# A change to a kernel

A Trainium2 kernel in raw Bass. Each change is traced through the code before it is run; then its result is given, and at the end why.

## The inputs

From the reference program:

~~~python
D_MODEL = 1024
BATCH = 1
SEQ = 2048
DEPTH = 1
N_META = 16
D_SSM = D_MODEL // 2
D_POOL = D_MODEL - D_SSM
SSM_GROUP = 16
SSM_GROUPS = D_SSM // SSM_GROUP
SSM_STATE = 64
POOL_WINDOWS = (2, 4, 8, 16)
POOL_GROUPS = len(POOL_WINDOWS)
POOL_GROUP_DIM = D_POOL // POOL_GROUPS
D_FF = ((8 * D_MODEL // 3 + 255) // 256) * 256
STEP_MIN = 1e-3
STEP_MAX = 1e-1
EPS = 1e-6
_first_inputs = first_inputs
_narrow_inputs = first_inputs
CHUNK = 64
D_MIX = D_MODEL
D_ATT = D_MIX // 2
N_ATT_HEADS = 8
ATT_HEAD_DIM = D_ATT // N_ATT_HEADS
LEFT_CHUNKS = 8
BAND = (LEFT_CHUNKS + 1) * CHUNK
REL_CLIP = 128
D_GLA_V = D_MIX - D_ATT
N_GLA_HEADS = 4
D_GLA_K = D_GLA_V // 2
GLA_HEAD_K = D_GLA_K // N_GLA_HEADS
GLA_HEAD_V = D_GLA_V // N_GLA_HEADS
GLA_LOW_RANK = 16
GLA_TAU = 16.0
D_PLE = 256
LN_EPS = 1e-5
RMS_EPS = 1e-6
DEEPNORM_ALPHA = (2.0 * DEPTH) ** 0.25
DEEPNORM_BETA = (8.0 * DEPTH) ** -0.25
D_IN_PROJ = 4 * D_ATT + 2 * D_GLA_K + 2 * D_GLA_V + GLA_LOW_RANK
def setup_inputs(seed=0):
    out = dict(first_inputs(seed))
    for name, value in second_inputs(seed + 1).items():
        if name != "x":
            out[name + "_2"] = value
    return out
def setup_inputs(seed=0):
    import zlib
    import numpy as np
    out = dict(_drawn_inputs(seed))
    spreads = {}
    factors = {}
    for name, (base, spread) in spreads.items():
        noise = np.random.default_rng([zlib.crc32(name.encode()), seed]).standard_normal(out[name].shape)
        drawn = base * np.exp(spread * noise) if base else spread * noise
        out[name] = __import__('jax').numpy.asarray(drawn.astype(out[name].dtype))
    for name, factor in factors.items():
        out[name] = (out[name] * factor).astype(out[name].dtype)
    return out
~~~

## The kernel

This version passes the check below. Parts that the changes do not touch are left out, as marked.

~~~python
import math
from contextlib import ExitStack
import numpy as np
import concourse.bass as bass
from concourse import mybir
F32 = mybir.dt.float32
F32R = mybir.dt.float32r
U32 = mybir.dt.uint32
ALU = mybir.AluOpType
ACT = mybir.ActivationFunctionType
P = 128
D = 1024
KT = D // P
TOK = 2048
META = 16
NT = TOK // P
CH = 8
NCH = (TOK + META) // CH
MCH = META // CH
G, H, PS = 32, 16, 64
NQ = G // 2
W5 = 512
DFF = 2816
NJ = DFF // P
HALF = TOK // 2
HT = HALF // P
NWIN = 4
EPS = 1e-6
LN_EPS = 1e-5
BAND_T = 5
BAND_W = BAND_T * P
NHEAD = 8
AD = 64
# ... lines 34 to 46 left out
    def up(self):
        self.n += 1
        return self.sem, self.by
class Core:
    def __init__(self, nc, ctx, t):
# ... lines 52 to 54 left out
        self.banks = [ctx.enter_context(nc.psum_tensor(f"bank{i}", [P, 2, W5], F32))
# ... lines 56 to 67 left out
    def events(self, engine, n):
        return [self.event(engine) for _ in range(n)]
    def loads(self, n, queue="sp"):
        return [self.event(queue, 16) for _ in range(n)]
    def stage(self, **programs):
        with self.nc.Block() as block:
            for engine in ("sync", "gpsimd", "scalar", "vector", "tensor"):
                if engine in programs:
                    {"sync": block.sync, "gpsimd": block.gpsimd, "scalar": block.scalar,
                     "vector": block.vector, "tensor": block.tensor}[engine](programs[engine])
        for kind, s in self.held:
            self.idle.setdefault(kind, []).append((s.sem, s.base + s.n * s.by))
        self.held = []
    def sb(self, stack, name, shape, dt=F32, side=None):
        n = self.names[name] = self.names.get(name, 0) + 1
        return stack.enter_context(self.nc.sbuf_tensor(
            name if n == 1 else f"{name}_{n}", shape, dt, side=side))
# ... lines 85 to 87 left out
    def bank(self, i):
        return self.banks[i // 2][:, i % 2, :]
# ... lines 90 to 105 left out
def spread(ap, n):
    return bass.AP(tensor=ap.tensor, offset=ap.offset, ap=[list(x) for x in ap.ap] + [[0, n]])
def low_part(e, lo, src, hi):
    return e.tensor_tensor(lo, src, hi.bitcast(F32), ALU.subtract)
def row_source(c, name, n=D):
    rows = c.t["rows"]
# ... lines 112 to 144 left out
def input_projection(c, u_grp, vT):
    t, bank, ident = c.t, c.bank, c.ident
# ... lines 147 to 149 left out
    with ExitStack() as st:
# ... lines 151 to 203 left out
        def gpsimd(e):
            e.memset(ident[:, :], 0.0).then_inc(*ident_made.up())
            e.wait_ge(*ident_made(1))
            e.affine_select(out=ident[:, :], in_=ident[:, :], compare_op=ALU.not_equal, fill=1.0,
                            base=0, pattern=[[-1, P]], channel_multiplier=1).then_inc(
                *ident_made.up())
            e.wait_ge(*ext_made(2))
            e.dma_start(ext_d[:, :], ext[:, :]).then_inc(*ext_st.up())
            e.wait_ge(*ext_st(1))
            e.dma_start(c.skew[:, :, :], bass.AP(
                tensor=ext_d[:, :].tensor, offset=0,
                ap=[[EXT, NHEAD], [0, P], [1, EXT]])).then_inc(*skew_st.up())
            e.wait_ge(*u_out(1))
            e.dma_start(c.u_meta[:, :], um[0:META, :]).then_inc(*um_st.up())
        def scalar(e):
# ... lines 219 to 240 left out
            for n in range(1, n_all + 1):
# ... lines 242 to 248 left out
                dst, src = um[:, :], bank(2 + 2 * (m % 2))
                if r >= 0:
                    dst = u_grp[:, r // CH, :, r % CH, :]
                    src = src.rearrange("p (g h) -> p g h", h=H)
# ... lines 253 to 255 left out
        def vector(e):
# ... lines 257 to 279 left out
            for n in range(1, n_all + 2):
# ... lines 281 to 296 left out
                if n >= 2:
                    m, r = n - 2, tiles[n - 2]
                    src = bank(6 + m % 2).rearrange("p (j c) -> p j c", j=NWIN)
                    if r < 0:
                        dst, src = vT[:, :, 0:META], src[:, :, 0:META]
                    else:
                        lo = META + (r // CH) * HALF + r % CH
                        dst = vT[:, :, lo:lo + CH * (P - 1) + 1:CH]
# ... lines 305 to 345 left out
        c.stage(sync=sync, gpsimd=gpsimd, scalar=scalar, vector=vector, tensor=tensor)
# ... lines 347 to 359 left out
def ssm_tables(c, tab):
    t, bank, ident = c.t, c.bank, c.ident
    TW = 64
    with ExitStack() as st:
        W = [c.sb(st, f"W{x}", [P, NQ, CH, H]) for x in "ri"]
# ... lines 365 to 386 left out
        def complex_product(tt, outr, outi, xr, xi, yr, yi, tmps_, done=None):
# ... lines 388 to 468 left out
        def vector(e):
# ... lines 470 to 474 left out
            def ready():
# ... lines 476 to 547 left out
        def tensor(e):
            e.wait_ge(*v_made(1))
            for g0 in range(0, G, 8):
# ... lines 551 to 553 left out
                for side in range(2):
                    rows = slice(PS * side, PS * (side + 1))
# ... lines 556 to 571 left out
def ssm_run(c, tab, u_grp, g_tok):
    bank, ident = c.bank, c.ident
    NX1, NS = NCH - 1, NCH - MCH
    with ExitStack() as st:
# ... lines 576 to 579 left out
        S = c.sb(st, "S_ring", [P, 3, 2, NS])
# ... lines 581 to 586 left out
        def gpsimd(e):
            for q in range(NQ):
                i, j = q % 2, q % 3
                c2, s2 = tab["Tc"][:, q, MCH:NCH], tab["Ts"][:, q, MCH:NCH]
                Rr, Ri = R[:, i, 0, 1:NX1], R[:, i, 1, 1:NX1]
                e.wait_ge(*scanned(2 * q + 2))
                if q:
                    e.wait_ge(*s_sum(2 * q))
                for k, (a, b) in enumerate(((Rr, c2), (Ri, s2), (Rr, s2), (Ri, c2))):
                    if k:
                        e.wait_ge(*s_mult(4 * q + k))
                    e.tensor_tensor(zz[:, k, 0:NS], a, b, ALU.mult).then_inc(*s_mult.up())
                e.wait_ge(*s_mult(4 * q + 4))
                if q >= 3:
                    e.wait_ge(*y_mm(q - 2))
                e.tensor_tensor(S[:, j, 0, :], zz[:, 0, :], zz[:, 1, :], ALU.subtract).then_inc(
                    *s_sum.up())
                e.wait_ge(*s_sum(2 * q + 1))
                e.tensor_tensor(S[:, j, 1, :], zz[:, 2, :], zz[:, 3, :], ALU.add).then_inc(
                    *s_sum.up())
        def scalar(e):
            for q in range(NQ + 3):
# ... lines 609 to 621 left out
                if q >= 3:
                    m = q - 3
                    src = bank(1).rearrange("p (g b s h) -> p g b s h", g=2, b=2, s=CH)
# ... lines 625 to 629 left out
        def vector(e):
            for q in range(NQ):
                i, j = q % 2, q % 3
                if q >= 3:
                    e.wait_ge(*y_mm(q - 2))
                e.tensor_copy(U[:, j, :, 0:MCH], um8[:, :, 2 * q:2 * q + 2].rearrange(
                    "p c g -> p g c")).then_inc(*u_meta.up())
                xr, xi = bank(2 + 2 * i)[:, 0:NX1], bank(3 + 2 * i)[:, 0:NX1]
                tc, ts = tab["Tc"][:, q, 1:NCH], tab["Ts"][:, q, 1:NCH]
                z_ = [z[:, k, 0:NX1] for k in range(4)]
                e.wait_ge(*x_mm(q + 1))
                for k, (a, b) in enumerate(((xr, tc), (xi, ts), (xi, tc), (xr, ts))):
                    e.tensor_tensor(z_[k], a, b, ALU.mult).then_inc(*z_mult.up())
                e.wait_ge(*z_mult(4 * q + 2))
                e.tensor_tensor(z_[0], z_[0], z_[1], ALU.add).then_inc(*z_sum.up())
                e.wait_ge(*z_mult(4 * q + 4))
                e.tensor_tensor(z_[2], z_[2], z_[3], ALU.subtract).then_inc(*z_sum.up())
                rho = bass.AP(tensor=tab["rho"][:, :].tensor, offset=tab["rho"][:, q:q + 1].offset,
                              ap=[list(tab["rho"][:, q:q + 1].ap[0]), [0, NX1]])
                e.wait_ge(*z_sum(2 * q + 2))
                if q >= 2:
                    e.wait_ge(*s_mult(4 * (q - 2) + 4))
                for k in range(2):
                    e.tensor_tensor_scan(R[:, i, k, 0:NX1], rho, z_[2 * k], 0.0, ALU.mult,
                                         ALU.add).then_inc(*scanned.up())
        def tensor(e):
            for q in range(NQ + 3):
# ... lines 657 to 672 left out
                if 2 <= q < NQ + 2:
# ... lines 674 to 678 left out
                    for g in range(2):
                        o, rows = bank(6 + g)[:, 0:NS], slice(PS * g, PS * (g + 1))
# ... lines 681 to 694 left out
        c.stage(gpsimd=gpsimd, scalar=scalar, vector=vector, tensor=tensor)
def gate_and_pool(c, g_tok, vT, yT):
    t, bank, ident = c.t, c.bank, c.ident
    L = META + TOK
    with ExitStack() as st:
# ... lines 700 to 713 left out
        def scalar(e):
            for n in range(17):
                k, m = divmod(n, 4)
                if n < 16:
# ... lines 718 to 721 left out
                    dst = yT[:, 4 + k, :].rearrange("d (b s p) -> d b p s", b=2, s=CH)[
# ... lines 723 to 795 left out
        c.stage(sync=sync, scalar=scalar, vector=vector, tensor=tensor)
def w_out_stage(c, yT):
    t, bank = c.t, c.bank
    NX, NB = 3, 7
    with ExitStack() as st:
# ... lines 801 to 835 left out
        def gpsimd(e):
            e.memset(ones[:, :], 1.0).then_inc(*ones_made.up())
        def scalar(e):
            def split_y(n):
                i, src = n % 2, yT[:, :, n * P:(n + 1) * P]
# ... lines 841 to 869 left out
        def vector(e):
            def split_y(n):
                i, src = n % 2, yT[:, :, n * P:(n + 1) * P]
# ... lines 873 to 953 left out
        c.stage(sync=sync, gpsimd=gpsimd, scalar=scalar, vector=vector, tensor=tensor)
class Leaving:
# ... lines 956 to 966 left out
    def events(self):
        c = self.c
        self.h_sq, self.h_root, self.h_n = c.events("act", 3)
        (self.h_gf, self.h_st, self.h_mv, self.h_eps, self.h_var, self.h_rl, self.h_shift,
         self.h_b) = c.events("dve", 8)
        self.h_g, = c.events("pool", 1)
        self.h2_st = c.loads(HT)
    def scalar(self, e, group, ready=None):
# ... lines 975 to 989 left out
    def vector(self, e, group, rows_in):
# ... lines 991 to 1011 left out
        e.reciprocal(self.rl[:, ts_], ss).then_inc(*self.h_rl.up())
# ... lines 1013 to 1015 left out
    def gpsimd(self, e, group):
        acc = self.acc
        for i in range(4 * group, 4 * group + 4):
            e.wait_ge(*self.h_n(i + 1))
            e.tensor_tensor(acc[:, i, :], acc[:, i, :], self.lg[:, :], ALU.mult).then_inc(
                *self.h_g.up())
# ... lines 1022 to 1031 left out
def feed_forward(c, leave, acc):
    t, bank, banks, ident = c.t, c.bank, c.banks, c.ident
    LAST = 2 * NJ - 1
    with ExitStack() as st:
# ... lines 1036 to 1049 left out
        up = t["w_up"][0].rearrange("(k p) f -> p k f", p=P)
# ... lines 1051 to 1054 left out
        scaled, n_low, gu_low, d_low, mult, f_low, added = c.events("dve", 7)
# ... lines 1056 to 1111 left out
        def gpsimd(e):
            leave.gpsimd(e, 0)
            leave.gpsimd(e, 1)
        def scalar(e):
            def turn(half, i):
                for g in range(2):
                    e.wait_ge(*z_turned(16 * half + 2 * i + g + 1))
                    e.activation(n_hi[:, 4 * g:4 * g + 4, i * P:(i + 1) * P],
                                 bank(2 * (i % 2) + g).rearrange("p (j c) -> p j c", j=4),
                                 ACT.Copy).then_inc(*n_high.up())
            def split_gate_up(J):
# ... lines 1123 to 1125 left out
                e.activation(wg_hi[:, J % 2], wst[:, 0:2], ACT.Copy).then_inc(*gu_high.up())
            def split_down(J):
# ... lines 1128 to 1130 left out
                e.activation(wd_hi[:, :], wst[:, 2, :], ACT.Copy).then_inc(*d_high.up())
            def gate_up(J, nh):
# ... lines 1133 to 1139 left out
                e.activation(f_hi[:, J % 2, nh * W5:(nh + 1) * W5], ff[:, nh, :],
                             ACT.Copy).then_inc(*f_high.up())
# ... lines 1142 to 1158 left out
        def vector(e):
            def scale(half, i):
# ... lines 1161 to 1164 left out
                e.scalar_tensor_tensor(z[:, x, :], z[:, x, :], c.rs2[:, r:r + 1], g2[:, :],
                                       ALU.mult, ALU.mult).then_inc(*scaled.up())
# ... lines 1167 to 1173 left out
            def split_gate_up(J):
                e.wait_ge(*gu_high(J + 1))
                low_part(e, wg_lo[:, J % 2], wst[:, 0:2], wg_hi[:, J % 2]).then_inc(*gu_low.up())
            def split_down(J):
                e.wait_ge(*d_high(J + 1))
                low_part(e, wd_lo[:, :], wst[:, 2, :], wd_hi[:, :]).then_inc(*d_low.up())
            def gate_up(J, nh):
# ... lines 1181 to 1186 left out
                low_part(e, f_lo[:, J % 2, cs], ff[:, nh, :], f_hi[:, J % 2, cs]).then_inc(
# ... lines 1188 to 1228 left out
        def tensor(e):
            def turn(half, i):
                e.wait_ge(*scaled(8 * half + i + 1))
# ... lines 1232 to 1255 left out
            def down(J, m):
                i, d, rows = J % 2, pair_of(J, m), slice(m * P, (m + 1) * P)
# ... lines 1258 to 1286 left out
        c.stage(sync=sync, gpsimd=gpsimd, scalar=scalar, vector=vector, tensor=tensor)
BLOCKS = (("v", 1024, W5, "tok"), ("k", 512, W5, "T"), ("q", 0, W5, "T"), ("ag", 1536, W5, "tok"),
          ("gqk", 2048, W5, "T"), ("gv", 2560, W5, "tok"), ("glr", 3584, 16, "T"),
          ("gg", 3072, W5, "tok"))
def project(c, leave):
    t, bank, ident = c.t, c.bank, c.ident
    p = {name: c.scratch("p_" + name, [w, TOK] if kind == "T" else [TOK, w])
         for name, _, w, kind in BLOCKS}
    nb = len(BLOCKS)
    runs = [(half, b) for half in range(2) for b in range(nb)]
    with ExitStack() as st:
# ... lines 1298 to 1334 left out
        def sync(e):
            for what, *at in order():
                if what == "weights":
                    n, = at
                    _, c0, w, _ = BLOCKS[runs[n][1]]
                    for piece in range(4):
                        x, k = piece % 2, 4 * n + piece
                        if k >= 2:
                            e.wait_ge(*w_low(k - 1))
                        e.dma_start(wst[:, x, :, 0:w], wv[:, 2 * piece:2 * piece + 2, c0:c0 + w]
                                    ).then_inc(*w_in[x].up())
                elif what == "leave":
                    leave.store(e, 1, at[0])
                elif what == "tile":
# ... lines 1349 to 1358 left out
        def gpsimd(e):
            for what, *at in order():
                if what == "normalise":
                    leave.gpsimd(e, at[0])
                elif what == "product":
                    n, m = at
                    cnt = behind[n] + m
                    half, b = runs[n]
                    name, _, w, kind = BLOCKS[b]
                    rows = min(w, P) if kind == "T" else P
                    if kind == "tok":
                        dst = p[name][half * HALF + m * P:half * HALF + (m + 1) * P, :]
                    else:
                        cc, t0 = m // 2, half * HALF + m % 2 * W5
                        dst = p[name][cc * P:cc * P + rows, t0:t0 + W5]
                    e.wait_ge(*out(cnt + 1))
                    e.dma_start(dst, o_sb[0:rows, cnt % 4, :]).then_inc(*out_st[cnt % 4].up())
        def scalar(e):
            for what, *at in order():
                if what == "weights":
                    n, = at
                    w = BLOCKS[runs[n][1]][2]
                    for piece in range(4):
                        x, ks = piece % 2, slice(2 * piece, 2 * piece + 2)
                        e.wait_ge(*w_in[x](2 * n + piece // 2 + 1))
                        if n >= 2 and piece == 0:
                            e.wait_ge(*product(behind[n - 1]))
                        e.activation(w_hi[:, n % 2, ks, 0:w], wst[:, x, :, 0:w],
                                     ACT.Copy).then_inc(*w_high.up())
                elif what == "normalise":
                    leave.scalar(e, at[0])
                elif what == "tile":
                    half, i = at
                    for g in range(2):
                        e.wait_ge(*h_turned(16 * half + 2 * i + g + 1))
                        e.activation(hT_hi[:, 4 * g:4 * g + 4, i * P:(i + 1) * P],
                                     bank(6 + g).rearrange("p (j c) -> p j c", j=4),
                                     ACT.Copy).then_inc(*h_high.up())
                elif what == "product":
                    n, m = at
                    cnt = behind[n] + m
                    name, _, w, kind = BLOCKS[runs[n][1]]
                    rows = min(w, P) if kind == "T" else P
# ... lines 1402 to 1405 left out
                    e.activation(o_sb[0:rows, cnt % 4, :], bank(cnt % 6)[0:rows, :],
                                 ACT.Silu if name in ("ag", "gg") else ACT.Copy,
                                 scale=scale).then_inc(*out.up())
        def vector(e):
            for what, *at in order():
                if what == "weights":
                    n, = at
                    w = BLOCKS[runs[n][1]][2]
                    for piece in range(4):
                        ks = slice(2 * piece, 2 * piece + 2)
                        e.wait_ge(*w_high(4 * n + piece + 1))
                        low_part(e, w_lo[:, n % 2, ks, 0:w], wst[:, piece % 2, :, 0:w],
                                 w_hi[:, n % 2, ks, 0:w]).then_inc(*w_low.up())
                elif what == "normalise":
                    leave.vector(e, at[0], None)
                elif what == "leave":
                    leave.shift_out(e, at[0])
                elif what == "tile":
                    half, i = at
                    for g in range(2):
                        ks, cs = slice(4 * g, 4 * g + 4), slice(i * P, (i + 1) * P)
                        e.wait_ge(*h_high(16 * half + 2 * i + g + 1))
                        low_part(e, hT_lo[:, ks, cs], bank(6 + g).rearrange("p (j c) -> p j c", j=4),
                                 hT_hi[:, ks, cs]).then_inc(*h_low.up())
        def tensor(e):
            for what, *at in order():
                if what == "tile":
# ... lines 1433 to 1441 left out
                elif what == "product":
# ... lines 1443 to 1445 left out
                    _, _, w, kind = BLOCKS[b]
# ... lines 1447 to 1452 left out
                    if kind == "tok":
                        ms = slice(m * P, (m + 1) * P)
                        done = contraction(
                            e, bank(cnt % 6), [(hT_hi[:, k, ms], hT_lo[:, k, ms]) for k in range(KT)],
                            [(w_hi[:, i, k, :], w_lo[:, i, k, :]) for k in range(KT)])
                    else:
                        cs, ts_ = (slice(x * y, (x + 1) * y) for x, y in ((m // 2, P), (m % 2, W5)))
                        done = contraction(
                            e, bank(cnt % 6), [(w_hi[:, i, k, cs], w_lo[:, i, k, cs])
                                               for k in range(KT)],
                            [(hT_hi[:, k, ts_], hT_lo[:, k, ts_]) for k in range(KT)])
                    done.then_inc(*product.up())
        c.stage(sync=sync, gpsimd=gpsimd, scalar=scalar, vector=vector, tensor=tensor)
    return p
def band_attention(c, p):
    bank, banks, ident = c.bank, c.banks, c.ident
    c.mix = mix = c.scratch("mix", [TOK, D])
    with ExitStack() as st:
        bias = c.sb(st, "bias", [P, NHEAD, BAND_W])
        q_src = c.sb(st, "q_src", [P, TOK])
        k_src = c.sb(st, "k_src", [P, TOK])
        q_st = c.sb(st, "q_stack", [P, 2, TOK], F32R)
        k_hi = c.sb(st, "k_hi", [P, 2, TOK], F32R)
        k_lo = c.sb(st, "k_lo", [P, 2, TOK], F32R)
        v_src = c.sb(st, "v_src", [P, NT, 2, AD])
        v_hl = c.sb(st, "v_hl", [P, 2, NT, 2, 2, AD], F32R)
        ag = c.sb(st, "ag_sb", [P, 2, NT, P])
        S = c.sb(st, "S_sb", [P, 3, BAND_W])
        E = c.sb(st, "E_sb", [P, 3, BAND_W])
# ... lines 1482 to 1494 stand in the diff
        def geometry(u):
            h, qt = units[u]
            nk = min(qt + 1, BAND_T)
# ... lines 1498 to 1513 stand in the diff
                            *src_in.up())
# ... lines 1515 to 1526 stand in the diff
                e.dma_start(bias[:, h:h + n, :], bass.AP(
                    tensor=c.skew[:, :, :].tensor, offset=P - 1 + h * P * EXT,
                    ap=[[EXT - 1, P], [P * EXT, n], [1, BAND_W]])).then_inc(*bias_in[h].up())
# ... lines 1530 to 1571 stand in the diff
                    e.wait_ge(*maxed(m + 1))
                    if m >= 3:
                        e.wait_ge(*E_turned(m - 2))
                    e.activation(E[:, m % 3, 0:W], S[:, m % 3, 0:W], ACT.Exp, scale=-1.0,
                                 bias=mx[:, m % 8, 0:1],
                                 accum_out=mx[:, m % 8, 1:2]).then_inc(*exped.up())
                if 2 <= u < n_units + 2:
                    m = u - 2
                    W = geometry(m)[4]
                    e.wait_ge(*E_turned(m + 1))
                    if m >= 3:
# ... lines 1583 to 1617 stand in the diff
                    e.wait_ge(*ET_high(m + 1))
                    low_part(e, ET_lo[:, m % 3, 0:W], joined(banks[1 + m % 2], W),
                             ET_hi[:, m % 3, 0:W]).then_inc(*ET_low.up())
                if u < n_units:
                    h, qt, nk, k0, W = geometry(u)
                    if qt == 0:
                        e.wait_ge(*ends(2 if h == 0 else 4))
                    e.wait_ge(*scored(u + 1))
                    if u >= 3:
                        e.wait_ge(*exped(u - 2))
# ... lines 1628 to 1663 stand in the diff
                        w = min(x + W5, W) - x
                        ks = slice(k0 * P + x, k0 * P + x + w)
                        for part, kk in enumerate((k_lo, k_hi)):
                            done = e.matmul(banks[0][:, x // W5, 0:w],
                                            q_st[:, i, qt * P:(qt + 1) * P], kk[:, i, ks],
                                            start=part == 0, stop=part == 1)
                    done.then_inc(*scored.up())
                if 2 <= u < n_units + 2:
                    m = u - 2
                    nk, pb = geometry(m)[2], banks[1 + m % 2]
                    e.wait_ge(*exped(m + 1))
                    if m >= 2:
                        e.wait_ge(*ET_low(m - 1))
                    for j in range(nk):
# ... lines 1678 to 1701 stand in the diff
    NC = TOK // C
    UT = 4
    UC = UT * P // C
    NU = NT // UT
    NA, NS = 3, 6
    mix = c.mix
    units = [(hp, n) for hp in range(2) for n in range(NU)]
    nu, nt = len(units), len(units) * UT
    sc = 1.0 / 16.0
    with ExitStack() as st:
        q, k, L, eL, eN, qf, tmp = (c.sb(st, n, [P, 2, W5]) for n in (
            "gq", "gk", "gL", "eL", "eN", "q_fwd", "g_tmp"))
        reset = c.sb(st, "reset", [P, W5])
        lend = c.sb(st, "lend", [P, 2, UC])
        dec = c.sb(st, "dec", [P, 2, UC])
        v = c.sb(st, "gv_sb", [P, 2, UT, 2 * P])
        gate = c.sb(st, "gg_sb", [P, 2, UT, 2 * P])
        raw = c.sb(st, "o_raw", [P, 2, UT, 2 * P])
        lr_ = c.sb(st, "glr_sb", [16, TOK])
        gw = c.sb(st, "w_gg", [16, 2 * P])
        mask = c.sb(st, "tri", [P, C])
        logs = c.sb(st, "log_sig", [P, 2, TOK])
        lgt = c.sb(st, "g_logit", [P, 2, TOK])
        att = c.sb(st, "g_att", [P, NA, 2, C])
# ... lines 1726 to 1732 left out
        qk_in, v_in, gg_in, w_in, gla_st = (c.loads(2) for _ in range(5))
# ... lines 1734 to 1739 left out
        def at(u):
            hp, n = units[u]
# ... lines 1742 to 1748 left out
        def sync(e):
            def fetch(u):
                hp, n, i = at(u)
                ts_, vs = slice(n * W5, (n + 1) * W5), slice(hp * 2 * P, (hp + 1) * 2 * P)
# ... lines 1753 to 1757 left out
                e.dma_start(v[:, i, :, :], p["gv"][ts_, vs].rearrange("(m p) c -> p m c", p=P)
                            ).then_inc(*v_in[i].up())
# ... lines 1760 to 1771 left out
            for m in range(nt + 2):
                u, m_ = divmod(m, UT)
# ... lines 1774 to 1785 left out
        def gpsimd(e):
            def gates(u):
                hp, n, i = at(u)
                if u == 0:
                    e.wait_ge(*gain_in(1))
                e.wait_ge(*gg_in[i](u // 2 + 1))
                for hh in range(2):
                    o_ = slice(hh * P, (hh + 1) * P)
                    g_ = gn[:, hp * 2 * P + hh * P:hp * 2 * P + (hh + 1) * P]
                    g_ = bass.AP(tensor=g_.tensor, offset=g_.offset,
                                 ap=[list(g_.ap[0]), [0, UT], [1, P]])
                    e.tensor_tensor(gate[:, i, :, o_], gate[:, i, :, o_], g_, ALU.mult).then_inc(
                        *gated.up())
            e.memset(reset[:, :], 1.0).then_inc(*consts.up())
            e.wait_ge(*consts(1))
            e.memset(reset[:, 0:W5:C], 0.0).then_inc(*consts.up())
            e.memset(mask[:, :], 1.0).then_inc(*consts.up())
            for x in range(2):
                e.wait_ge(*consts(3 + x))
                e.affine_select(out=mask[C * x:C * (x + 1), :], in_=mask[C * x:C * (x + 1), :],
                                compare_op=ALU.is_ge, fill=0.0, base=0, pattern=[[1, C]],
                                channel_multiplier=-1).then_inc(*consts.up())
            e.wait_ge(*consts(5))
            for u in range(nu):
                gates(u)
        def scalar(e):
# ... lines 1812 to 1835 left out
            for m in range(nt + 2):
                u, m_ = divmod(m, UT)
                if m < nt:
                    y, ay = m % 2, m % NA
                    for hh in range(2):
# ... lines 1841 to 1843 left out
                        e.activation(att[:, ay, hh, :], bank(((0, 1), (2, 5))[y][hh])[:, C:2 * C],
                                     ACT.Copy).then_inc(*anti.up())
# ... lines 1846 to 1848 left out
                    e.activation(kdT[:, y, :], bank(7)[:, 0:P], ACT.Copy).then_inc(*kdT_out.up())
# ... lines 1850 to 1867 left out
                if kt is not None:
                    pair, k_ = (out_w, kt) if kt < KT else (ple_w, kt - KT)
                    e.wait_ge(*w_in[kt % 2](kt // 2 + 1))
                    e.activation(pair[0][:, k_, :], w_st[:, kt % 2, :], ACT.Copy).then_inc(
                        *w_high.up())
        def vector(e):
# ... lines 1874 to 1877 left out
            def sums(u):
# ... lines 1879 to 1889 left out
                e.tensor_tensor(tmp[:, i, :].rearrange("p (n c) -> p n c", c=C),
                                spread(lend[:, i, :], C),
# ... lines 1892 to 1924 left out
            def finish(u):
# ... lines 1926 to 1930 left out
                e.reciprocal(ssq[:, i], ssq[:, i]).then_inc(*rstd.up())
# ... lines 1932 to 1946 left out
            for m in range(nt + 2):
# ... lines 1948 to 1973 left out
                if kt is not None:
                    pair, k_ = (out_w, kt) if kt < KT else (ple_w, kt - KT)
                    e.wait_ge(*w_high(kt + 1))
                    low_part(e, pair[1][:, k_, :], w_st[:, kt % 2, :], pair[0][:, k_, :]).then_inc(
                        *w_low.up())
        def tensor(e):
# ... lines 1980 to 1985 left out
            for m in range(nt + 2):
# ... lines 1987 to 2009 left out
                if 1 <= m <= nt:
# ... lines 2011 to 2013 left out
                    if w % UT == 0:
                        e.wait_ge(*v_in[i](w // UT // 2 + 1))
# ... lines 2016 to 2050 left out
        c.stage(sync=sync, gpsimd=gpsimd, scalar=scalar, vector=vector, tensor=tensor)
def output_block(c, out_w, ple_w):
    t, bank, ident = c.t, c.bank, c.ident
    KP = 2
    NR = 4
    with ExitStack() as st:
# ... lines 2057 to 2079 left out
        scaled, shifted = c.events("pool", 2)
        m_turned, r_turned, p_turned, wo_mm, ple_mm, gate_mm = c.events("pe", 6)
        def sync(e):
            def fetch(n):
                rows, x = slice(n * P, (n + 1) * P), n % NR
                if n >= 2:
                    e.wait_ge(*m_turned(2 * (n - 2) + 2))
                e.dma_start(mix[:, n % 2, :], c.mix[rows, :]).then_inc(*mix_in[n % 2].up())
# ... lines 2088 to 2091 left out
                e.dma_start(r[:, x, :], c.h2[rows, :]).then_inc(*r_in[x].up())
                if n >= 3:
                    e.wait_ge(*p_turned(n - 2))
                e.dma_start(pin[:, n % 3, :], t["p_2"][0, 0, rows, :]).then_inc(*p_in[n % 3].up())
# ... lines 2096 to 2114 left out
        def gpsimd(e):
            e.wait_ge(*rows_in(3))
            for n in range(NT):
                x = n % NR
                e.wait_ge(*normed(n + 1))
                e.tensor_tensor(r[:, x, :], r[:, x, :], lg[:, :], ALU.mult).then_inc(*scaled.up())
                e.wait_ge(*scaled(n + 1))
                e.tensor_tensor(r[:, x, :], r[:, x, :], lb[:, :], ALU.add).then_inc(*shifted.up())
        def scalar(e):
            def half_high(dst, b, turned, n, g_, done):
                e.wait_ge(*turned(2 * n + g_ + 1))
                e.activation(dst[:, 4 * g_:4 * g_ + 4, :], bank(b).rearrange("p (j c) -> p j c", j=4),
                             ACT.Copy).then_inc(*done.up())
            for g_ in range(2):
                half_high(x_hi, 4 + g_, m_turned, 0, g_, m_high)
            for k in range(KT):
                e.wait_ge(*w_in[k % 2](k // 2 + 1))
                e.activation(g_hi[:, k, :], r[:, 2 + k % 2, :], ACT.Copy).then_inc(*w_high.up())
            for n in range(NT + 1):
                if n >= 1:
# ... lines 2135 to 2137 left out
                    e.activation(p_hi[:, :, :], bank(2)[:, 0:KP * P].rearrange(
                        "p (j c) -> p j c", j=KP), ACT.Copy).then_inc(*p_high.up())
# ... lines 2140 to 2153 left out
        def vector(e):
# ... lines 2155 to 2161 left out
            for k in range(KT):
                e.wait_ge(*w_high(k + 1))
                low_part(e, g_lo[:, k, :], r[:, 2 + k % 2, :], g_hi[:, k, :]).then_inc(*w_low.up())
# ... lines 2165 to 2270 left out
        c.stage(sync=sync, gpsimd=gpsimd, scalar=scalar, vector=vector, tensor=tensor)
# ... lines 2272 to 2318 left out
~~~

## The check

Each version is built for the chip and then run in the instruction-level simulator with its race detector on. The run must end, and the outputs must be finite and agree with the reference within bounds. A version can fail by a data race, a semaphore race, a deadlock, NaN or inf, wrong values, a read of memory that it has not written, or a refusal by the build. The simulator fills memory that was never written with NaN and refuses most reads of bytes that still belong to an earlier tile.

## Change 1, to the kernel above

~~~diff
--- before.py
+++ after.py
@@ -1482,13 +1482,14 @@
         ET_hi = c.sb(st, "ET_hi", [P, 3, BAND_W], F32R)
         ET_lo = c.sb(st, "ET_lo", [P, 3, BAND_W], F32R)
         o = c.sb(st, "att_sb", [P, 2, NT, P])
-        lo_half = c.sb(st, "lo_half", [P, 2, AD])
-        mx = c.sb(st, "mx", [P, 8, 3])
+        lo_half = c.sb(st, "lo_half", [P, 4, 4, AD])
+        mx = c.sb(st, "mx", [P, 8, 2])
+        rc = c.sb(st, "rc", [P, 2, 4])
         src_in, v_in = c.loads(2)
         ag_in, bias_in, att_st = c.loads(2), c.loads(2), c.loads(2)
-        k_high, q_high, v_high, exped, ET_high = c.events("act", 5)
-        (k_low, q_low, v_low, ends, maxed, ET_low, recip, halved, summed, att_out) = c.events(
-            "dve", 10)
+        high0, exped, ET_high, halved = c.events("act", 4)
+        low0, ends, maxed, ET_low, recip, summed, scaled = c.events("dve", 7)
+        k_high, q_high, v_high, k_low, q_low, v_low, att_out = c.events("pool", 7)
         scored, E_turned, valued = c.events("pe", 3)
         units = [(h, qt) for h in range(NHEAD) for qt in range(NT)]
         n_units = len(units)
@@ -1498,16 +1499,23 @@
             return h, qt, nk, qt + 1 - nk, nk * P
         def joined(pb, W):
             return pb[:, :, :].rearrange("p a b -> p (a b)")[:, 0:W]
+        n_groups = n_units // 4
         def step(u):
             h, qt = units[u] if u < n_units else (NHEAD, 0)
             if h + 1 >= NHEAD:
                 return None, None
             return h + 1 if qt == 2 else None, (h + 1, qt - 4) if qt >= 4 else None
+        def k_split(h, n):
+            return (low0(3 * n + 2),) if h == 0 else (k_low(4 * h + n - 3), q_low(4 * h + n - 3))
+        def v_split(hp, n):
+            return low0(3 * n + 3) if hp == 0 else v_low(4 * hp + n - 3)
+        def src_free(h):
+            return low0(11) if h == 0 else q_low(4 * h)
         def sync(e):
             def load_head(h):
                 rows = slice(h * AD, (h + 1) * AD)
                 if h:
-                    e.wait_ge(*q_low(4 * h))
+                    e.wait_ge(*src_free(h - 1))
                 for name, buf in (("q", q_src), ("k", k_src)):
                     for x in range(2):
                         e.dma_start(buf[AD * x:AD * (x + 1), :], p[name][rows, :]).then_inc(
@@ -1515,12 +1523,12 @@
                 if h % 2 == 0:
                     hp, cs = h // 2, slice(h * AD, (h + 2) * AD)
                     if hp:
-                        e.wait_ge(*v_low(4 * hp))
+                        e.wait_ge(*v_split(hp - 1, 3))
                     e.dma_start(v_src[:, :, :, :].rearrange("p m h c -> p m (h c)"),
                                 p["v"][:, cs].rearrange("(m p) c -> p m c", p=P)).then_inc(
                         *v_in.up())
                     if hp >= 2:
-                        e.wait_ge(*att_out(16 * (2 * (hp - 2) + 2)))
+                        e.wait_ge(*att_out(8 * (hp - 2) + 8))
                     e.dma_start(ag[:, hp % 2, :, :], p["ag"][:, cs].rearrange(
                         "(m p) c -> p m c", p=P)).then_inc(*ag_in[hp % 2].up())
             def load_bias(h, n):
@@ -1530,42 +1538,29 @@
             load_head(0)
             load_bias(0, 1)
             load_bias(1, NHEAD - 1)
-            for u in range(n_units + 4):
+            for u in range(n_units + 8):
                 head, _ = step(u)
                 if head is not None:
                     load_head(head)
-                if u >= 4 and (u - 4) % 32 == 31:
-                    hp = (u - 4) // 32
-                    e.wait_ge(*att_out(u - 3))
+                if u >= 8 and (u - 8) % 32 == 31:
+                    hp = (u - 8) // 32
+                    e.wait_ge(*att_out(8 * hp + 8))
                     e.dma_start(mix[:, hp * P:(hp + 1) * P].rearrange("(m p) c -> p m c", p=P),
                                 o[:, hp % 2, :, :]).then_inc(*att_st[hp % 2].up())
             for x in range(2):
                 e.wait_ge(*att_st[x](2))
         def scalar(e):
-            def split(h, piece):
-                what, n = divmod(piece, 4)
-                i, ns, hp = h % 2, slice(n * W5, (n + 1) * W5), h // 2
-                if what < 2:
-                    if piece == 0:
-                        e.wait_ge(*src_in(4 * h + 4))
-                        if h >= 2:
-                            e.wait_ge(*scored(16 * (h - 1)))
-                    dst, src, done = ((k_hi, k_src, k_high), (q_st, q_src, q_high))[what]
-                    e.activation(dst[:, i, ns], src[:, ns], ACT.Copy).then_inc(*done.up())
-                elif h % 2 == 0:
-                    ms = slice(4 * n, 4 * n + 4)
-                    if n == 0:
-                        e.wait_ge(*v_in(hp + 1))
-                        if hp >= 2:
-                            e.wait_ge(*valued(16 * (2 * (hp - 2) + 2)))
-                    e.activation(v_hl[:, hp % 2, ms, :, 0, :], v_src[:, ms, :, :],
-                                 ACT.Copy).then_inc(*v_high.up())
-            for piece in range(12):
-                split(0, piece)
-            for u in range(n_units + 4):
-                _, piece = step(u)
-                if piece:
-                    split(*piece)
+            def split_first(n):
+                ns, ms = slice(n * W5, (n + 1) * W5), slice(4 * n, 4 * n + 4)
+                e.wait_ge(*src_in(4))
+                e.activation(k_hi[:, 0, ns], k_src[:, ns], ACT.Copy).then_inc(*high0.up())
+                e.activation(q_st[:, 0, ns], q_src[:, ns], ACT.Copy).then_inc(*high0.up())
+                e.wait_ge(*v_in(1))
+                e.activation(v_hl[:, 0, ms, :, 0, :], v_src[:, ms, :, :], ACT.Copy).then_inc(
+                    *high0.up())
+            for n in range(4):
+                split_first(n)
+            for u in range(n_units + 5):
                 if 1 <= u <= n_units:
                     m = u - 1
                     W = geometry(m)[4]
@@ -1583,35 +1578,76 @@
                         e.wait_ge(*valued(m - 2))
                     e.activation(ET_hi[:, m % 3, 0:W], joined(banks[1 + m % 2], W),
                                  ACT.Copy).then_inc(*ET_high.up())
-        def vector(e):
+                if u >= 8 and u % 4 == 0:
+                    g = u // 4 - 2
+                    e.wait_ge(*valued(4 * g + 4))
+                    if g >= 4:
+                        e.wait_ge(*att_out(g - 3))
+                    e.activation(lo_half[:, g % 4, :, :], bank(6 + g % 2).rearrange(
+                        "p (m c) -> p m c", m=4)[:, :, AD:P], ACT.Copy).then_inc(*halved.up())
+        def gpsimd(e):
             def split(h, piece):
-                what, n = divmod(piece, 4)
+                n, what = divmod(piece, 3)
                 i, ns, hp, low = h % 2, slice(n * W5, (n + 1) * W5), h // 2, slice(AD, P)
                 if what == 0:
-                    e.wait_ge(*k_high(4 * h + n + 1))
+                    e.wait_ge(*src_in(4 * h + 4))
+                    if n == 0 and h >= 2:
+                        e.wait_ge(*scored(16 * (h - 1)))
+                    e.tensor_copy(k_hi[:, i, ns], k_src[:, ns]).then_inc(*k_high.up())
+                    e.wait_ge(*k_high(4 * h + n - 3))
                     low_part(e, k_lo[:, i, ns], k_src[:, ns], k_hi[:, i, ns]).then_inc(*k_low.up())
                 elif what == 1:
-                    e.wait_ge(*q_high(4 * h + n + 1))
+                    e.tensor_copy(q_st[:, i, ns], q_src[:, ns]).then_inc(*q_high.up())
+                    e.wait_ge(*q_high(4 * h + n - 3))
                     low_part(e, q_st[low, i, ns], q_src[low, ns], q_st[low, i, ns]).then_inc(
                         *q_low.up())
+                    e.wait_ge(*q_low(4 * h + n - 3))
                 elif h % 2 == 0:
                     ms = slice(4 * n, 4 * n + 4)
-                    e.wait_ge(*v_high(4 * hp + n + 1))
+                    if n == 0:
+                        e.wait_ge(*v_in(hp + 1))
+                        if hp >= 2:
+                            e.wait_ge(*valued(16 * (2 * (hp - 2) + 2)))
+                    e.tensor_copy(v_hl[:, hp % 2, ms, :, 0, :], v_src[:, ms, :, :]).then_inc(
+                        *v_high.up())
+                    e.wait_ge(*v_high(4 * hp + n - 3))
                     low_part(e, v_hl[:, hp % 2, ms, :, 1, :], v_src[:, ms, :, :],
                              v_hl[:, hp % 2, ms, :, 0, :]).then_inc(*v_low.up())
+            for u in range(n_units + 5):
+                _, piece = step(u)
+                if piece:
+                    split(*piece)
+                if u >= 8 and u % 4 == 0:
+                    g = u // 4 - 2
+                    h, qt = units[4 * g]
+                    hp, i, rows = h // 2, h // 2 % 2, slice(AD * (h % 2), AD * (h % 2 + 1))
+                    if h % 2 == 0 and qt == 0:
+                        e.wait_ge(*ag_in[i](hp // 2 + 1))
+                        if hp >= 2:
+                            e.wait_ge(*att_st[i](hp // 2))
+                    e.wait_ge(*scaled(g + 1))
+                    e.tensor_tensor(o[:, i, qt:qt + 4, rows], lo_half[:, g % 4, :, :],
+                                    ag[:, i, qt:qt + 4, rows], ALU.mult).then_inc(*att_out.up())
+        def vector(e):
+            def split_first(n):
+                ns, ms, low = slice(n * W5, (n + 1) * W5), slice(4 * n, 4 * n + 4), slice(AD, P)
+                e.wait_ge(*high0(3 * n + 1))
+                low_part(e, k_lo[:, 0, ns], k_src[:, ns], k_hi[:, 0, ns]).then_inc(*low0.up())
+                e.wait_ge(*high0(3 * n + 2))
+                low_part(e, q_st[low, 0, ns], q_src[low, ns], q_st[low, 0, ns]).then_inc(*low0.up())
+                e.wait_ge(*high0(3 * n + 3))
+                low_part(e, v_hl[:, 0, ms, :, 1, :], v_src[:, ms, :, :],
+                         v_hl[:, 0, ms, :, 0, :]).then_inc(*low0.up())
             def end_bands(h, n):
                 e.wait_ge(*bias_in[h](1))
                 e.memset(bias[0:64, h:h + n, BAND_W - 64:BAND_W], -NEG).then_inc(*ends.up())
                 e.memset(bias[64:P, h:h + n, 0:64], -NEG).then_inc(*ends.up())
-            for piece in range(12):
-                split(0, piece)
+            for n in range(4):
+                split_first(n)
             end_bands(0, 1)
-            for u in range(n_units + 4):
+            for u in range(n_units + 5):
                 if u == NT - 1:
                     end_bands(1, NHEAD - 1)
-                _, piece = step(u)
-                if piece:
-                    split(*piece)
                 if 3 <= u < n_units + 3:
                     m = u - 3
                     W = geometry(m)[4]
@@ -1628,36 +1664,31 @@
                     e.tensor_tensor_reduce(
                         S[:, u % 3, 0:W], joined(banks[0], W), bias[:, h, BAND_W - W:BAND_W], 1.0,
                         3e38, ALU.add, ALU.min, mx[:, u % 8, 0:1]).then_inc(*maxed.up())
-                if 2 <= u < n_units + 2:
-                    m = u - 2
-                    e.wait_ge(*exped(m + 1))
-                    e.reciprocal(mx[:, m % 8, 2:3], mx[:, m % 8, 1:2]).then_inc(*recip.up())
-                if u >= 4:
-                    m = u - 4
-                    h, qt, nk, k0, W = geometry(m)
-                    hp, y, pb = h // 2, m % 2, bank(6 + m % 2)
-                    i, rows = hp % 2, slice(AD * (h % 2), AD * (h % 2 + 1))
-                    e.wait_ge(*valued(m + 1))
-                    e.tensor_copy(lo_half[:, y, :], pb[:, AD:P]).then_inc(*halved.up())
-                    e.wait_ge(*halved(m + 1))
-                    e.tensor_tensor(lo_half[:, y, :], lo_half[:, y, :], pb[:, 0:AD],
-                                    ALU.add).then_inc(*summed.up())
-                    e.wait_ge(*summed(m + 1))
-                    if h % 2 == 0 and qt == 0:
-                        e.wait_ge(*ag_in[i](hp // 2 + 1))
-                        if hp >= 2:
-                            e.wait_ge(*att_st[i](hp // 2))
-                    e.scalar_tensor_tensor(
-                        o[:, i, qt, rows], lo_half[:, y, :], mx[:, m % 8, 2:3], ag[:, i, qt, rows],
-                        ALU.mult, ALU.mult).then_inc(*att_out.up())
+                if 5 <= u and u % 4 == 1 and u // 4 <= n_groups:
+                    g = u // 4 - 1
+                    e.wait_ge(*exped(4 * g + 4))
+                    if g >= 2:
+                        e.wait_ge(*scaled(g - 1))
+                    e.reciprocal(rc[:, g % 2, :], mx[:, 4 * (g % 2):4 * (g % 2) + 4, 1]).then_inc(
+                        *recip.up())
+                if u >= 8 and u % 4 == 0:
+                    g = u // 4 - 2
+                    half = lo_half[:, g % 4, :, :]
+                    e.wait_ge(*halved(g + 1))
+                    e.tensor_tensor(half, half, bank(6 + g % 2).rearrange(
+                        "p (m c) -> p m c", m=4)[:, :, 0:AD], ALU.add).then_inc(*summed.up())
+                    e.wait_ge(*summed(g + 1))
+                    e.wait_ge(*recip(g + 1))
+                    e.tensor_tensor(half, half, spread(rc[:, g % 2, :], AD), ALU.mult).then_inc(
+                        *scaled.up())
         def tensor(e):
             for u in range(n_units + 4):
                 if u < n_units:
                     h, qt, nk, k0, W = geometry(u)
                     i = h % 2
-                    if qt == 0:
-                        e.wait_ge(*k_low(4 * h + 4))
-                        e.wait_ge(*q_low(4 * h + 4))
+                    if qt % 4 == 0:
+                        for ready in k_split(h, qt // 4):
+                            e.wait_ge(*ready)
                     if u:
                         e.wait_ge(*maxed(u))
                     for x in range(0, W, W5):
@@ -1678,24 +1709,24 @@
                         done = e.transpose(pb[:, j // 4, (j % 4) * P:(j % 4 + 1) * P],
                                            E[:, m % 3, j * P:(j + 1) * P], ident[:, :])
                     done.then_inc(*E_turned.up())
-                if u >= 4:
+                if 4 <= u:
                     m = u - 4
                     h, qt, nk, k0, W = geometry(m)
-                    hp, x = h // 2, m % 3
+                    hp, x, g = h // 2, m % 3, m // 4
                     e.wait_ge(*ET_low(m + 1))
-                    if h % 2 == 0 and qt == 0:
-                        e.wait_ge(*v_low(4 * hp + 4))
-                    if m >= 2:
-                        e.wait_ge(*summed(m - 1))
+                    if h % 2 == 0 and qt % 4 == 0:
+                        e.wait_ge(*v_split(hp, qt // 4))
+                    if m % 4 == 0 and g >= 2:
+                        e.wait_ge(*summed(g - 1))
                     for j in range(nk):
                         for half in (ET_lo, ET_hi):
                             done = e.matmul(
-                                bank(6 + m % 2)[:, 0:P], half[:, x, j * P:(j + 1) * P],
+                                bank(6 + g % 2)[:, m % 4 * P:(m % 4 + 1) * P], half[:, x, j * P:(j + 1) * P],
                                 v_hl[:, hp % 2, k0 + j, h % 2, :, :].rearrange("p a c -> p (a c)"),
                                 start=j == 0 and half is ET_lo,
                                 stop=j == nk - 1 and half is ET_hi)
                     done.then_inc(*valued.up())
-        c.stage(sync=sync, scalar=scalar, vector=vector, tensor=tensor)
+        c.stage(sync=sync, gpsimd=gpsimd, scalar=scalar, vector=vector, tensor=tensor)
 def gated_linear_attention(c, p, out_w, ple_w):
     t, bank, banks, ident = c.t, c.bank, c.banks, c.ident
     C = 64
~~~

### Trace

1. Hunks in order.
- Buffers: `lo_half` becomes [P,4,4,64], `mx` becomes [P,8,2], and `rc` [P,2,4] is new. Events are redistributed as act 4, dve 7, pool 7.
- Helpers: `k_split`, `v_split`, `src_free` and `n_groups` are new.
- sync: source-free waits and `att_out` counts change, and stores move to u=39, 71, 103, 135.
- scalar: only head 0 is split here (`high0`). A new group copy of bank 6/7 feeds `lo_half`.
- gpsimd: new program. It splits heads 1..7 and does the gate multiply into `o`.
- vector: head 0 lows (`low0`), a grouped `reciprocal`, and a grouped sum and scale.
- tensor: readiness waits come per four units. Four units share one bank, at columns `m % 4 * P`.

2. Names and space. The unpackings match: `high0, exped, ET_high, halved` is 4, the dve list is 7 and the pool list is 7, 18 events as before. `lo_half` grows from 512 to 4096 B, `mx` shrinks from 96 to 64 B, and `rc` adds 32 B. The listed stage buffers sum to: bias 20480, q_src+k_src 16384, q_st+k_hi+k_lo 49152, v_src 8192, v_hl 32768, ag 16384, S+E+ET_hi+ET_lo 30720, o 16384, lo_half 4096, mx+rc 96, or 194656 B. The usable space is about 208 KiB. Persistent tensors are mostly in left-out lines, so the full total cannot be formed; about 18 KB remains for them.

3. Head 0. ACT increments `high0` in order k, q, v for each n. DVE waits 3n+1, 3n+2, 3n+3 and increments `low0` in the same order. `k_split(0, n)` waits 3n+2, which covers k (3n+1) and q. `v_split(0, n)` waits 3n+3. For n=3, q is count 11, as in `src_free(0)`, and v is 12, as in `v_split(0,3)`. Does a low count cover the ACT write of `k_hi`? DVE waited on `high0` before issuing, so the order is transitive.

4. Does a later DMA increment disturb a wait on `src_in(4)`? The last such wait on ACT is at n=3, ahead of `high0(11)`. Head 1's load waits `low0(11)`. For pool heads the n=3 wait precedes `q_low(4*h)`, which gates the next load. The single v wait per pair is likewise ahead of `v_low(4*hp)`.

5. Pool counts for h≥1. Pieces 0..11 run at qt 4..15 with `n, what = divmod(piece, 3)`. Head 1, n=0 gives `k_low` 1, and `4*h+n-3` is 1. Head 7, n=3 gives 28, and the formula gives 28. For v, hp=1 n=0 gives 1 and hp=3 n=3 gives 12, both matching. Each low part waits its own high part. Both instructions give a core the same partitions, and the wait stands between them anyway.

6. Overwrites by Pool. Head 2 writes slot 0, read by head 0: `scored(16 * (h - 1))` is `scored(16)`, all of head 0. `q_st` and `k_lo` are written later on the same queue. For hp=2, `valued(32)` covers pair 0. Is the n=3 `k_low` read finished when sync sees `q_low(4*h)`? Before that q low part, Pool waits for `q_high`, whose copy spans all partitions. Each core reaches its share of that copy only after its share of `k_low`. That closes it.

7. Tensor readiness. A unit at qt reads k and v tiles up to qt, and q tile qt. The waits at qt 0, 4, 8, 12 with n=qt//4 cover them. The v wait is skipped for odd h, but the even head already waited all four.

8. Shared PSUM bank. Units 0..3 write bank 6 at columns 0, 128, 256, 384. Each `start` clears written bits for the whole bank, so would a later unit damage an earlier one? The Trainium skill's PSUM page says bits and not data are cleared; unit 0's chain ends before unit 1 starts in program order, so no partial sum is open. Unit 3 ends at column 512, exactly 2 KiB.

9. Bank reuse. ACT copies group g after `valued(4 * g + 4)`, while PE continues in the other bank. DVE reads the bank only after `halved(g+1)`. PE re-enters at m=4g with `summed(g-1)`, which says group g-2 was summed; that implies ACT's read finished too. At g=2 the value is 1, right. No two engines meet in bank 6 or 7. DVE has one PSUM input and Pool has none.

10. `mx` and `rc`. At u=5 DVE waits `exped(4)` and reads slots 0..3, column 1. ACT next writes slot 0 column 1 for unit 8, after `maxed(9)`, issued on DVE at u=8 behind that reciprocal in the DVE's strict FIFO queue. `maxed` for unit 8 writes column 0 only, whose reader unit 0's exp is covered by the earlier `exped` wait. `rc` slot g%2 waits `scaled(g-1)`, group g-2's reader, and the scaling waits `recip(g+1)`. `spread` gives [P,4,64], matching `half`.

11. `lo_half` ring. Group 4 waits `att_out(1)`, Pool's read of group 0. The chain runs ACT `halved`, DVE `summed`, DVE `scaled`, Pool, with a wait at each link.

12. Output. Each head pair has 32 units, so 8 groups. Sync waits `att_out(8*hp+8)`. The `ag` reload for hp=2 waits `att_out(8)`. Pool's first write for hp=2 waits `att_st[0](1)`. The rows match: `units[4*g]` starts at qt 0, 4, 8 or 12 and never crosses a head.

13. Last trips. u=129 gives reciprocal g=31. u=132, the last of `n_units+5`, gives g=31 on ACT, DVE and Pool. PE reaches u=131, so `valued(128)` arrives. Sync reaches 135 for hp=3, with `att_out(32)`.

14. Cycle question. ACT at u=8 waits `valued(4)`, issued by PE at u=7. That needs `ET_low(4)` from DVE u=6, and ACT work from u≤6. DVE at 8 waits ACT at 8; PE at 12 (m=8) waits `summed(1)` from DVE at 8. Pool at 8 waits DVE at 8. At u=16, ACT's g=2 needs nothing from Pool; g=4 at u=24 needs Pool's u=8. PE at 16 waits `k_low(1)`, produced by Pool at u=4 after the load from sync at u=2. Sync at u=50 needs `q_low(12)` from Pool u=46. Every edge points backward.

15. Rounding. Pool's `tensor_copy` now makes the F32R high halves that ACT made. Are the values still split? `low_part` subtracts whatever high was stored. The Trainium skill does not say how Pool rounds into F32R, and nothing printed shows a fault.

16. Weighing. No fault was found. The riskiest new access is the four-unit shared bank with its two readers, closed by `e.wait_ge(*summed(g - 1))` together with `e.wait_ge(*halved(g + 1))`. Pool's F32R copy and unseen persistent space remain as residual risk. The forecast is that the version passes.

Verdict before the run: it passes the check (chance of passing: 86 in 100).

### Result

The version passed the check. It also gave the right result on a Trainium2 chip.

## Why change 1 passed

A near version failed with a data race:

~~~text
RaceCondition: Single-core race (core 0)
WRITE(lo_half) without proper synchronization with prior op READ(lo_half) which is Pool instruction #368, but this WRITE is only synchronized with Pool instructions through #363.
Prior Instruction I-19930 :  PL TensorTensor wait:S[dve_step23]>=99 out=[dt.float32@att_sb_set:[[4096, 128], [128, 4], [1, 64]]] in=[dt.float32@lo_half_set:[[512, 128], [1, 256]], dt.float32@ag_sb_set:[[4096, 128], [128, 4], [1, 64]]] op=AluOpType.mult  update:S[pool_step63]++1
[cut]
~~~

From that version to this one:

~~~diff
--- before.py
+++ after.py
@@ -1483,5 +1483,5 @@
         ET_lo = c.sb(st, "ET_lo", [P, 3, BAND_W], F32R)
         o = c.sb(st, "att_sb", [P, 2, NT, P])
-        lo_half = c.sb(st, "lo_half", [P, 2, 4, AD])
+        lo_half = c.sb(st, "lo_half", [P, 4, 4, AD])
         mx = c.sb(st, "mx", [P, 8, 2])
         rc = c.sb(st, "rc", [P, 2, 4])
@@ -1582,7 +1582,7 @@
                     g = u // 4 - 2
                     e.wait_ge(*valued(4 * g + 4))
-                    if g >= 2:
-                        e.wait_ge(*scaled(g - 1))
-                    e.activation(lo_half[:, g % 2, :, :], bank(6 + g % 2).rearrange(
+                    if g >= 4:
+                        e.wait_ge(*att_out(g - 3))
+                    e.activation(lo_half[:, g % 4, :, :], bank(6 + g % 2).rearrange(
                         "p (m c) -> p m c", m=4)[:, :, AD:P], ACT.Copy).then_inc(*halved.up())
         def gpsimd(e):
@@ -1627,5 +1627,5 @@
                             e.wait_ge(*att_st[i](hp // 2))
                     e.wait_ge(*scaled(g + 1))
-                    e.tensor_tensor(o[:, i, qt:qt + 4, rows], lo_half[:, g % 2, :, :],
+                    e.tensor_tensor(o[:, i, qt:qt + 4, rows], lo_half[:, g % 4, :, :],
                                     ag[:, i, qt:qt + 4, rows], ALU.mult).then_inc(*att_out.up())
         def vector(e):
@@ -1674,8 +1674,6 @@
                 if u >= 8 and u % 4 == 0:
                     g = u // 4 - 2
-                    half = lo_half[:, g % 2, :, :]
+                    half = lo_half[:, g % 4, :, :]
                     e.wait_ge(*halved(g + 1))
-                    if g >= 2:
-                        e.wait_ge(*att_out(g - 1))
                     e.tensor_tensor(half, half, bank(6 + g % 2).rearrange(
                         "p (m c) -> p m c", m=4)[:, :, 0:AD], ALU.add).then_inc(*summed.up())
~~~

The easiest place to break is the `lo_half` ring. ACT writes a slot, DVE sums and scales it in place, and Pool reads it last, for the gate multiply. So the next ACT copy into a slot must be ordered behind Pool's read, not DVE's scale.

Here group g waits `att_out(g - 3)`, which counts the reads of groups 0 to g-4. Group g-4 is the last user of slot `g % 4`; group 4 waits `att_out(1)`.

The near version had two slots, and ACT waited `scaled(g - 1)`. That proves only that DVE has scaled group g-2, the very event that lets Pool start reading it. Its `att_out(g - 1)` wait stood on DVE after `halved(g + 1)`, so after ACT's overwrite. The message names the pair's first half: a Pool TensorTensor reading `lo_half`, instruction #368, while the write is synchronized with Pool only through #363. The writer's instruction is cut from the message; the code makes it likely the ACT copy.

The deciding rule comes from the code and the message: with no barrier between, another engine's overwrite of a slot needs a wait that covers its last reader's completion. DVE's sum and scale follow by `halved`, so the removed DVE wait is not needed.

The trace in hindsight. The forecast was right. Step 11 decided it: "Group 4 waits `att_out(1)`, Pool's read of group 0", with a wait at each link, which is the line the near version lacked.

Step 2 is false in "18 events as before": the old act and dve events were 5 + 10 = 15, and the new total is 4 + 7 + 7 = 18. Step 5 is false in "Both instructions give a core the same partitions": the q copy starts at partition 0 and its low part at 64, so the cores' shares differ; `e.wait_ge(*q_high(4 * h + n - 3))` orders them.

The pass settles step 2's open space total. Step 15's doubt over Pool's F32R copies is settled by both the simulator and the chip run, which gave right results.

To carry over. When a buffer's last reader moves to another engine, check that the first engine to overwrite the slot waits on that reader's completion for the group that last used it; a wait on the step before the read, or one placed on a later writer, does not protect it.
